# A change to a kernel

A Trainium2 kernel in raw Bass. Each change is traced through the code before it is run; then its result is given, and at the end why.

## The inputs

From the reference program:

~~~python
D_MODEL = 1024
BATCH = 1
SEQ = 512
DEPTH = 2
N_MIXERS = 2
N_RET_LAYERS = (DEPTH + 1) // 2
N_GDN_LAYERS = DEPTH // 2
RET_HEADS = 4
RET_QK_DIM = D_MODEL // RET_HEADS
RET_V_DIM = 2 * D_MODEL // RET_HEADS
RET_QK_W = RET_HEADS * RET_QK_DIM
RET_V_W = RET_HEADS * RET_V_DIM
RET_IN_W = 2 * RET_QK_W + 2 * RET_V_W
RET_CHUNK = 128
ROPE_BASE = 10000.0
GDN_HEADS = 8
GDN_K_DIM = D_MODEL // GDN_HEADS
GDN_V_DIM = D_MODEL // GDN_HEADS
GDN_QK_W = GDN_HEADS * GDN_K_DIM
GDN_V_W = GDN_HEADS * GDN_V_DIM
GDN_CONV_CH = 2 * GDN_QK_W + GDN_V_W
GDN_IN_W = GDN_CONV_CH + GDN_V_W + 2 * GDN_HEADS
GDN_CHUNK = 64
CONV_WIDTH = 4
D_FF = 4 * D_MODEL
EPS = 1e-6
kernel_name = "hybrid_retention_gated_deltanet_trunk"
_drawn_inputs = setup_inputs
def setup_inputs(seed: int = 0) -> dict:
    key = jax.random.key(seed)
    ks = jax.random.split(key, 16)
    nr, nd = N_RET_LAYERS, N_GDN_LAYERS
    nrm = jax.random.normal
    x = nrm(ks[0], (BATCH, SEQ, D_MODEL), jnp.float32)
    norm_gains = 1.0 + 0.02 * nrm(ks[1], (DEPTH, 4, D_MODEL), jnp.float32)
    ret_w_in = nrm(ks[2], (nr, D_MODEL, RET_IN_W), jnp.float32) * D_MODEL ** -0.5
    ret_gn_gain = 1.0 + 0.02 * nrm(ks[3], (nr, RET_V_W), jnp.float32)
    ret_w_out = nrm(ks[4], (nr, RET_V_W, D_MODEL), jnp.float32) * RET_V_W ** -0.5
    gdn_w_in = nrm(ks[5], (nd, D_MODEL, GDN_IN_W), jnp.float32) * D_MODEL ** -0.5
    gdn_conv_w = nrm(ks[6], (nd, CONV_WIDTH, GDN_CONV_CH), jnp.float32) * CONV_WIDTH ** -0.5
    gdn_a_log = jnp.log(jax.random.uniform(ks[7], (nd, GDN_HEADS), jnp.float32, 1.0, 16.0))
    dt = jnp.exp(jax.random.uniform(ks[8], (nd, GDN_HEADS), jnp.float32,
                                    float(np.log(1e-3)), float(np.log(1e-1))))
    gdn_dt_bias = dt + jnp.log(-jnp.expm1(-dt))
    gdn_norm_gain = 1.0 + 0.02 * nrm(ks[9], (nd, GDN_V_DIM), jnp.float32)
    gdn_w_out = nrm(ks[10], (nd, GDN_V_W, D_MODEL), jnp.float32) * GDN_V_W ** -0.5
    mlp_w_up = nrm(ks[11], (DEPTH, D_MODEL, D_FF), jnp.float32) * D_MODEL ** -0.5
    mlp_w_down = nrm(ks[12], (DEPTH, D_FF, D_MODEL), jnp.float32) * D_FF ** -0.5
    return {"x": x, "norm_gains": norm_gains,
            "ret_w_in": ret_w_in, "ret_gn_gain": ret_gn_gain, "ret_w_out": ret_w_out,
            "gdn_w_in": gdn_w_in, "gdn_conv_w": gdn_conv_w, "gdn_a_log": gdn_a_log,
            "gdn_dt_bias": gdn_dt_bias, "gdn_norm_gain": gdn_norm_gain, "gdn_w_out": gdn_w_out,
            "mlp_w_up": mlp_w_up, "mlp_w_down": mlp_w_down}
def setup_inputs(seed=0):
    import zlib
    import numpy as np
    out = dict(_drawn_inputs(seed))
    spreads = {}
    factors = {}
    for name, (base, spread) in spreads.items():
        noise = np.random.default_rng([zlib.crc32(name.encode()), seed]).standard_normal(out[name].shape)
        drawn = base * np.exp(spread * noise) if base else spread * noise
        out[name] = __import__('jax').numpy.asarray(drawn.astype(out[name].dtype))
    for name, factor in factors.items():
        out[name] = (out[name] * factor).astype(out[name].dtype)
    return out
~~~

## The kernel

This version passes the check below. Parts that the changes do not touch are left out, as marked.

~~~python
from contextlib import ExitStack
import numpy as np
import concourse.bass as bass
from concourse import mybir
F32 = mybir.dt.float32
F32R = mybir.dt.float32r
U8 = mybir.dt.uint8
BF16 = mybir.dt.bfloat16
ALU = mybir.AluOpType
ACT = mybir.ActivationFunctionType
AX = mybir.AxisListType
P = 128
D = 1024
T = 512
KT = D // P
TT = T // P
FF = 4 * D
EPS = 1e-6
RH, RQK, RV = 4, D // 4, 2 * D // 4
# ... lines 20 to 22 left out
CONV = 4
# ... lines 24 to 53 left out
    def tile(self, name, shape, dtype, at=None):
        size = int(np.prod(shape[1:])) * {U8: 1, BF16: 2}.get(dtype, 4)
        if at is None:
            at = self.place(size)
        return self.nc.alloc_sbuf_tensor_at(name, list(shape), dtype, offset=at)
def hybrid_trunk(nc, x, norm_gains, ret_w_in, ret_gn_gain, ret_w_out, gdn_w_in, gdn_conv_w, gdn_a_log,
                 gdn_dt_bias, gdn_norm_gain, gdn_w_out, mlp_w_up, mlp_w_down, rope_c, decay_c, square_c,
                 join_c, out):
    plan = Plan(nc)
    KB = 1024
    resid = plan.tile("resid", [P, TT, D], F32)
    act_at = plan.place(32 * KB)
    act_hi = plan.tile("act_hi", [P, KT, T], F32R, act_at)
    act_lo = plan.tile("act_lo", [P, KT, T], F32R, act_at + 16 * KB)
    w_raw = plan.tile("w_raw", [P, 2, CK, GC], F32)
    w_hi = plan.tile("w_hi", [P, 2, CK, GC], F32R)
    w_lo = plan.tile("w_lo", [P, 2, CK, GC], F32R)
    gains_at = plan.place(8 * KB)
    gains = plan.tile("gains", [P, 2, D], F32, gains_at)
    square = plan.tile("square", [P, 3, P], F32)
    ident, tri, ones = (square[:, n, :] for n in range(3))
    dump_at = plan.place(2 * KB)
    dump = plan.tile("dump", [P, D], BF16, dump_at)
    stat = plan.tile("stat", [P, 12, TT], F32)
    SS_MIX, ROOT_MIX, SS_RES, ROOT_RES, NEWTON, RSTD_MIX, RSTD_RES, EPS_COL, SS_HALF, HALF_EPS = \
        0, 1, 2, 3, 4, 7, 8, 9, 10, 11
    eps = stat[:, EPS_COL, 0:1]
    big_at = plan.place(0)
    def big(name, shape, dtype, kb):
        made = plan.tile(name, shape, dtype, big_at + int(kb * KB))
        size = int(np.prod(shape[1:])) * {U8: 1, BF16: 2}.get(dtype, 4)
        assert big_at + int(kb * KB) + size <= nc.sbuf_usable_end
        return made
    normed = big("normed", [P, 2, D], F32, 64)
    mix = big("mix", [P, TT, D], F32, 80)
    qk_t = big("qk_t", [P, 2 * KT, T], F32, 0)
    v_tm = big("v_tm", [P, TT, 2 * D], F32, 32)
    gate = big("gate", [P, TT, 2 * D], F32, 64)
    rope_tmp = big("rope_tmp", [P, 4, T], F32, 64)
    rope = big("rope", [P, 2, T], F32, 72)
# ... lines 94 to 99 stand in the diff
    hid_hi = big("hid_hi", [P, HALF_TILES, T], F32R, 0)
    hid_lo = big("hid_lo", [P, HALF_TILES, T], F32R, 32)
    relu = big("relu", [P, 4, T], F32, 64)
    side_hi = [big(f"side_hi{n}", [P, CK, GC], F32R, 8 * n) for n in range(4)]
    side_lo = [big(f"side_lo{n}", [P, CK, GC], F32R, 32 + 8 * n) for n in range(4)]
    HI = [w_hi[:, 0, :, :], w_hi[:, 1, :, :]] + [t[:, :, :] for t in side_hi]
# ... lines 106 to 133 left out
    ct = plan.tile("ct", [P, 16, UNITS], F32, dump_at)
    inv_t = plan.tile("inv_t", [P, UNITS, P], F32, act_at)
    inv = plan.tile("inv", [P, UNITS // 2, P], F32, act_at + 16 * KB)
    half_prod = plan.tile("half_prod", [P, UNITS // 2, P], F32, act_at + 24 * KB)
    k_grown = plan.tile("k_grown", [P, UNITS // 2, P], F32, act_at + 24 * KB)
    states = [plan.tile(f"state{n}", [P, GH, P], F32, act_at + (16 + 12 * n) * KB) for n in range(2)]
    o_sq = plan.tile("o_sq", [P, GH, P], F32, act_at + 20 * KB)
    v_new = plan.tile("v_new", [P, GH, P], F32, act_at + 24 * KB)
    block_x = plan.tile("block_x", [P, BLOCK, BLOCK], F32, gains_at)
# ... lines 143 to 146 left out
    tall = lambda b: b[:, :].rearrange("p (k t) -> p k t", k=4)
# ... lines 148 to 155 left out
    RET_QK, RET_V, RET_G, RET_OUT = take(4, 2), take(4, 2), take(4, 2), take(2, 4)
    MLP = [take_mlp()]
    GDN_K, GDN_V, GDN_Q, GDN_Z, GDN_OUT = (take(2, 2) for _ in range(5))
    MLP.append(take_mlp())
    CHUNKS = count[1]
    FIRST_CHUNK = [0, MLP[0][0][0][1], GDN_K[1], MLP[1][0][0][1]]
# ... lines 162 to 164 left out
    with ExitStack() as ctx:
        bank = [ctx.enter_context(nc.psum_tensor(f"bank{n}", [P, T], F32)) for n in range(8)]
        sems = {}
        def sem(name):
            if name not in sems:
                sems[name] = ctx.enter_context(nc.semaphore(name))
            return sems[name]
        def y_bank(n):
            return bank[n if n < 4 else 4 + n % 4]
# ... lines 174 to 184 left out
            def link(self, ins):
                self.n += 1
                ins.then_inc(self.sem, 1)
                self.eng.wait_ge(self.sem, self.n)
# ... lines 189 to 191 left out
        chunk_used = sem("chunk_used")
        bank_full = sem("bank_full")
        emptied = sem("emptied")
# ... lines 195 to 234 left out
        def _(pool):
            def low_part(raw, before, slot, pieces=1):
                for half in range(2):
                    pool.wait_ge(w_high, before + (half + 1))
                    for n in range(pieces):
                        k = half * CK // 2 + n
                        kt = slice(k, k + CK // 2 // pieces)
                        done = nc.gpsimd.tensor_tensor(LO[slot][:, kt, :], w_raw[:, raw, kt, :],
                                                       HI[slot][:, kt, :].bitcast(F32), ALU.subtract)
                    done.then_inc(w_ready, 1)
            def low_parts(first, last):
                with pool.Fori(first // 2, last // 2) as i:
                    for s in range(2):
                        low_part(s, i * 4 + 2 * s, s)
            def low_side(c, slot, pieces=1):
                low_part(c % 2, 2 * c, slot, pieces)
            def low_head(b):
                c = FIRST_CHUNK[b]
                for j in (0, 1, 2, 3):
                    low_side(c + j, HEAD_SLOTS[b][j])
            def norm_share(b):
                for m in range(2):
                    if b:
                        pool.wait_ge(sem("residual_done"), TT * (b - 1) + m + 1)
                        pool.wait_ge(sem("acts_transposed"), TT * (b - 1) + m + 3)
                    else:
                        pool.wait_ge(sem(f"x_landed{m}"), 16)
                    pool.wait_ge(sem("gains_landed"), GAINS_LANDED[b])
                    share = normed[:, m, GC:2 * GC]
                    nc.gpsimd.tensor_tensor(share, resid[:, m, GC:2 * GC], gains[:, 1, GC:2 * GC], ALU.mult)\
# ... lines 265 to 271 stand in the diff
            low_head(1)
            low_parts(FIRST_CHUNK[1] + 4, FIRST_CHUNK[2] - 2)
            low_side(FIRST_CHUNK[2] - 2, TAIL_SLOTS[2])
            low_side(FIRST_CHUNK[2] - 1, TAIL_SLOTS[3])
            norm_share(2)
            low_side(GDN_K[1], 0)
            low_side(GDN_K[1] + 1, 1)
            pool.wait_ge(bank_full, 4 * GDN_K[0])
# ... lines 280 to 283 left out
            low_parts(GDN_K[1] + 4, GDN_Q[1])
# ... lines 285 to 294 left out
            def grow_q(first, last):
                for h in range(first, last):
# ... lines 297 to 301 left out
            pool.wait_ge(bank_full, 4 * GDN_OUT[0])
# ... lines 303 to 307 left out
            for i in (2, 3):
                q = slice(i * BLOCK, (i + 1) * BLOCK)
# ... lines 310 to 339 left out
        def _(pe):
# ... lines 341 to 344 left out
            def part(c, j, parity, chunks, m, features_out, a_hi, a_lo, tokens=slice(0, T), fresh=False, slot=None):
                hi, lo = HI[j % 2 if slot is None else slot], LO[j % 2 if slot is None else slot]
                mm = slice(m * P, (m + 1) * P)
                dst = bank[4 * parity + m][:, tokens] if features_out else bank[4 * parity + m][:, :]
                for kt in range(CK):
                    if fresh and kt % (CK // 2) == 0:
                        pe.wait_ge(w_ready, c * 2 + (2 * j + 1 + kt // (CK // 2)))
                    k = j * CK + kt
                    ends = (k == 0, k == chunks * CK - 1)
                    if features_out:
                        done = three(dst, hi[:, kt, mm], lo[:, kt, mm], a_hi[:, k, tokens], a_lo[:, k, tokens], *ends)
                    else:
                        done = three(dst, a_hi[:, k, mm], a_lo[:, k, mm], hi[:, kt, :], lo[:, kt, :], *ends)
                return done
            def group(c, parity, chunks, features_out, a_hi, a_lo, aside={}, tiles=None):
                for j in range(chunks):
                    if tiles is not None:
                        pe.wait_ge(tiles[0], tiles[1] + CK * (j + 1))
                    for m in range(4):
                        done = part(c, j, parity, chunks, m, features_out, a_hi, a_lo, fresh=m == 0)
                        if j == chunks - 1:
                            done.then_inc(bank_full, 1)
                        elif m == 3:
                            done.then_inc(chunk_used, 1)
                        if (j, m) in aside:
                            aside[j, m]()
            def turn_tile(b, m):
                if b and m < 2:
                    pe.wait_ge(emptied, 4 * (NEXT_GROUP[b] - 1))
# ... lines 374 to 381 left out
            def last_group(norm, start, a_hi, a_lo):
                g0, c0, _ = start
                c = c0 + 2
                pe.wait_ge(emptied, 4 * g0)
                for m, j in ((0, 0), (1, 0), (0, 1), (1, 1), (2, 0), (3, 0), (2, 1), (3, 1)):
# ... lines 387 to 389 left out
                    if j:
                        done.then_inc(bank_full, 1)
                    elif m == 3:
                        done.then_inc(chunk_used, 1)
            def tail(norm, start, a_hi, a_lo):
                g0, c0, _ = start
                c = c0 + 4
                def one(m, j):
                    done = part(c, j, 1, 4, m, False, a_hi, a_lo, fresh=m == 0, slot=TAIL_SLOTS[j])
                    if j == 3:
                        done.then_inc(bank_full, 1)
                    elif m == 3:
                        done.then_inc(chunk_used, 1)
                pe.wait_ge(emptied, 4 * g0)
# ... lines 404 to 419 left out
            def groups(start, n, chunks, features_out, a_hi, a_lo):
                g0, c0, _ = start
                if g0:
                    pe.wait_ge(emptied, 4 * (g0 - 1))
                def pair(i):
                    group(i * (2 * chunks) + c0, 0, chunks, features_out, a_hi, a_lo)
                    if g0 or i:
                        pe.wait_ge(emptied, i * 8 + 4 * g0)
                    group(i * (2 * chunks) + (c0 + chunks), 1, chunks, features_out, a_hi, a_lo)
                if n == 2 or not g0:
                    for i in range(n // 2):
                        if i:
                            pe.wait_ge(emptied, i * 8 + 4 * (g0 - 1))
                        pair(i)
                    return
                with pe.Fori(0, n // 2) as i:
                    pair(i)
                    pe.wait_ge(emptied, i * 8 + 4 * (g0 + 1))
            def begin(b, between=None, within=None):
                c = FIRST_CHUNK[b]
                slots = HEAD_SLOTS[b]
                early, late = slice(0, 2 * P), slice(2 * P, T)
# ... lines 442 to 444 left out
                elif b == 3:
                    turn_tile(b, 1)
                pe.wait_ge(sem("act_low"), 2 * (TT * b + 2))
                for j in range(2):
                    for m in range(4):
                        part(c, j, 0, 2, m, True, act_hi, act_lo, early, fresh=m == 0, slot=slots[j])
                turn_tile(b, 2)
                if b:
                    pe.wait_ge(emptied, 4 * NEXT_GROUP[b])
                for j in range(2):
                    for m in range(4):
                        part(c + 2, j, 1, 2, m, True, act_hi, act_lo, early, fresh=m == 0, slot=slots[2 + j])
# ... lines 457 to 461 left out
                for g in range(2):
                    for j in range(2):
                        for m in range(4):
                            done = part(c + 2 * g, j, g, 2, m, True, act_hi, act_lo, late, slot=slots[2 * g + j])
                            if j:
                                done.then_inc(bank_full, 1)
                        if j == 0:
                            done.then_inc(chunk_used, 1)
                        if within and (g, j) == (0, 0):
                            within()
            def rest(start, n):
                g0, c0, _ = start
                for i in range(2, n):
# ... lines 475 to 486 stand in the diff
                        done.then_inc(sem("scored"), 1)
                scores(0)
# ... lines 489 to 509 stand in the diff
                        done = pe.transpose(y_bank(n)[:, f * P:(f + 1) * P],
                                            gate[:, m, h * RV + f * P:h * RV + (f + 1) * P], ident)
                    done.then_inc(sem("y_transposed"), 1)
            def mlp(layer):
                for half, (up, down) in enumerate(MLP[layer]):
                    if half:
                        groups(up, 4, 2, True, act_hi, act_lo)
                    else:
                        begin(2 * layer + 1)
                        rest(up, 4)
                    g0, c0, _ = down
                    pe.wait_ge(emptied, 4 * (g0 - 1))
                    group(c0, 0, 4, False, hid_hi, hid_lo, tiles=(sem("hid_low"), HALF_TILES * (2 * layer + half)))
                    if half:
                        tail(2 * layer + 2, down, hid_hi, hid_lo)
                    else:
                        pe.wait_ge(emptied, 4 * g0)
                        group(c0 + 4, 1, 4, False, hid_hi, hid_lo)
            def unit(t, u):
                return t[:, u // TT, u % TT * P:(u % TT + 1) * P]
            def drained(gi):
# ... lines 531 to 537 left out
                if gi == 5:
                    pe.wait_ge(sem("kq_squared"), 2 * GH)
                    pe.wait_ge(emptied, 4 * GDN_Z[0])
            def turn(src, h, b, done):
                for n in range(TT):
                    last = pe.transpose(bank[b][:, n * P:(n + 1) * P], src[:, h, n * P:(n + 1) * P], ident)
                last.then_inc(sem(done), 1)
            def turn_k(first):
                pe.wait_ge(emptied, 4 * GDN_V[0])
# ... lines 547 to 553 left out
            def turn_q(first):
                pe.wait_ge(emptied, 4 * GDN_Z[0])
# ... lines 556 to 560 left out
            def turn_v(first):
                pe.wait_ge(emptied, 4 * (GDN_Q[0] + 1))
# ... lines 563 to 594 left out
            def triangles(first):
# ... lines 596 to 598 left out
                for i in range(2):
                    if first % 4 == 0:
                        pe.wait_ge(emptied, 4 * (g - 1) + 2 * i + 2)
# ... lines 602 to 604 left out
            def delta_projections():
# ... lines 606 to 625 left out
                for gi, (start, features_out, aside) in enumerate((
# ... lines 627 to 633 left out
                    pe.wait_ge(emptied, 4 * (start[0] + p - 1))
# ... lines 635 to 641 left out
            def delta_rule():
                pe.wait_ge(emptied, 4 * GDN_OUT[0])
# ... lines 644 to 696 left out
                for n in range(TT):
# ... lines 698 to 712 left out
                    for q in range(2):
# ... lines 714 to 727 left out
                        for r in range(4):
                            h = 4 * q + r
                            u = h * TT + n
                            cols = slice(r * P, (r + 1) * P)
# ... lines 732 to 746 left out
            def first_gdn_out():
                c = GDN_OUT[1]
                pe.wait_ge(sem("o_out"), 2 * TT)
                for m, j in ((0, 0), (1, 0), (2, 0), (0, 1), (3, 0), (1, 1), (2, 1), (3, 1)):
# ... lines 751 to 753 left out
                    done = part(c, j, 0, 2, m, False, go_hi, go_lo, fresh=m == 0)
                    if j:
                        done.then_inc(bank_full, 1)
                    elif m == 3:
                        done.then_inc(chunk_used, 1)
            pe.wait_ge(sem("const_landed"), 16)
            begin(0)
# ... lines 761 to 767 stand in the diff
            delta_projections()
            delta_rule()
            first_gdn_out()
            last_group(3, GDN_OUT, go_hi, go_lo)
            mlp(1)
        @block.scalar
        def _(act):
            chain = Chain(act, "act_step")
            def high(raw, slot=None):
                for half in range(2):
                    kt = slice(half * CK // 2, (half + 1) * CK // 2)
                    act.activation(HI[raw if slot is None else slot][:, kt, :], w_raw[:, raw, kt, :], ACT.Copy)\
# ... lines 780 to 783 left out
            def splits(start, i, chunks, first=1, last=None):
                g0, c0, u0 = start
                for j in range(first, (last or chunks) + 1):
                    act.wait_ge(w_landed[j % 2], i * (8 * chunks) + 16 * ((c0 + j) // 2 + 1))
                    if j == 1:
                        if g0 or not isinstance(i, int) or i:
                            act.wait_ge(bank_full, i * 4 + 4 * g0)
                    else:
                        act.wait_ge(chunk_used, i * (chunks - 1) + (u0 + j - 1))
                    high(j % 2)
            def empty(start, i, p, m, dst, func=ACT.Copy):
                act.wait_ge(bank_full, i * 4 + (4 * start[0] + m + 1))
                act.activation(dst, bank[4 * p + m][:, :], func).then_inc(emptied, 1)
# ... lines 797 to 801 left out
            def root(m, ss, to, bias, done):
                act.activation(stat[:, to, m:m + 1], stat[:, ss, m:m + 1], ACT.Sqrt, scale=1.0 / D, bias=bias)\
                    .then_inc(sem(done), 1)
            def sum_squares(src, m, where):
                chain.link(act.activation(dump[:, 0:src.shape[-1]], src, ACT.Square, accum_out=stat[:, where, m:m + 1]))
            def tail_splits(start):
                g0, c0, u0 = start
                act.wait_ge(chunk_used, u0 + 3 + 1)
                split_one(c0 + 4 + 2, TAIL_SLOTS[2])
                split_one(c0 + 4 + 3, TAIL_SLOTS[3])
            def half_squares(b):
                for m in range(TT):
                    act.wait_ge(emptied, 4 * (NEXT_GROUP[b] - 2) + m + 1)
# ... lines 815 to 817 left out
            def mix_root(b, m):
                if b == 0:
                    return
                act.wait_ge(emptied, 4 * (NEXT_GROUP[b] - 1) + m + 1)
# ... lines 822 to 847 left out
            def third_split(start):
                g0, c0, u0 = start
                act.wait_ge(chunk_used, u0 + 1)
                split_one(c0 + 4, 0)
            def norms(b, ready):
# ... lines 853 to 862 left out
                if b:
                    act.wait_ge(chunk_used, ready)
# ... lines 865 to 868 left out
                if b == 3:
                    act.wait_ge(bank_full, 4 * NEXT_GROUP[b])
# ... lines 871 to 873 left out
                if b == 2:
                    act.wait_ge(bank_full, 4 * NEXT_GROUP[b])
# ... lines 876 to 884 left out
            chain.link(act.activation(stat[:, ROOT_MIX, 0:1], eps, ACT.Sqrt))
# ... lines 886 to 891 left out
            for i in range(4):
                if i == 1:
                    act.wait_ge(bank_full, 4)
                    split_one(5, 1)
                elif i:
# ... lines 897 to 906 left out
            with act.Fori(0, 2) as i2:
                for p in range(2):
                    i = i2 * 2 + p
                    splits(RET_G, i, 2)
                    for m in range(4):
                        empty(RET_G, i, p, m, gate[:, m, bass.ds(i * GC, GC)], ACT.Silu)
            act.dma_start(decay[:, :, :], decay_c).then_inc(sem("decay_landed"), 16)
# ... lines 914 to 935 stand in the diff
            tail_splits(RET_OUT)
            norms(1, RET_OUT[2] + 3 + 3)
            def mlp(layer):
                def up_group(i, p):
                    if half or isinstance(i, int) and i > 2:
                        splits(up, i, 2)
                    elif i == 1:
                        act.wait_ge(bank_full, 4 * up[0] + 4)
                        split_one(up[1] + 5, 1)
                    elif i == 2:
# ... lines 946 to 965 left out
                splits(down, 1, 4, last=1)
# ... lines 967 to 985 left out
            act.activation(ba_hi[:, :, 0:2 * GH], ba_raw[:, :, :], ACT.Copy).then_inc(sem("ba_high"), 1)
# ... lines 987 to 991 left out
            def begin_taps(gi, m):
                start, dest, tile0 = order[gi // 2]
                p = gi % 2
                act.wait_ge(bank_full, 4 * (start[0] + p) + m + 1)
                act.activation(dest[:, 4 * p + m, :], bank[4 * p + m][:, :], ACT.Copy,
                               scale=conv_w[:, CONV - 1, tile0 + 4 * p + m:tile0 + 4 * p + m + 1])\
                    .then_inc(sem("taps_begun"), 1)
            def silu(gi):
                for m in range(4):
                    act.wait_ge(emptied, 4 * (order[gi // 2][0][0] + gi % 2) + m + 1)
# ... lines 1002 to 1018 left out
            def tri_exps(first):
                for h in (first, first + 1):
                    act.wait_ge(sem("tri_rows"), h + 1)
                    b = (0 if h < 4 else 4) + 2 * (h % 2)
                    for n in range(TT):
                        u = h * TT + n
                        done = act.activation(attn[:, u, :], bank[b][:, n * P:(n + 1) * P], ACT.Exp,
                                              bias=col[:, NEG_GCUM, u:u + 1])
# ... lines 1027 to 1042 left out
            for gi in range(8):
                start, p = (GDN_K, GDN_V, GDN_Q, GDN_Z)[gi // 2], gi % 2
                if gi == 1:
                    act.wait_ge(bank_full, 4 * GDN_K[0] + 4)
# ... lines 1047 to 1049 left out
                elif gi == 0:
# ... lines 1051 to 1055 left out
                    act.activation(conv_w[:, :, :].rearrange("p j k -> p (j k)"), bank[5][:, 2 * P:2 * P + rows],
                                   ACT.Copy).then_inc(sem("small_out"), 1)
# ... lines 1058 to 1075 left out
                if gi == 7:
                    act.wait_ge(sem("kq_x_made"), 2)
                    act.activation(ct[:, 3, :], ct[:, 1, :], ACT.Sqrt).then_inc(sem("kq_rooted"), 1)
# ... lines 1079 to 1110 left out
                if gi == 2:
                    act.wait_ge(sem("kq_x_made"), 1)
                    act.activation(ct[:, 2, :], ct[:, 0, :], ACT.Sqrt).then_inc(sem("kq_rooted"), 1)
            def k_back(h):
                act.wait_ge(sem("k_turned"), h + 1)
                act.activation(gk[:, h, :], bank[h % 2][:, :], ACT.Copy).then_inc(sem("k_turned_out"), 1)
# ... lines 1117 to 1122 left out
            for i in range(2):
                q = slice(i * BLOCK, (i + 1) * BLOCK)
                act.activation(inv_t[q, :, q], flipped[q, :, :], ACT.Copy).then_inc(sem("low_seeded"), 1)
# ... lines 1126 to 1134 left out
            for batch in range(2):
                heads = range(4 * batch, 4 * batch + 4)
                for level in range(len(LEVELS)):
                    for r in range(4):
                        act.wait_ge(sem("inv_turned"), step + r + 1)
                        act.activation(inv[:, 4 * r:4 * r + 4, :], tall(bank[r]), ACT.Copy)\
                            .then_inc(sem("inv_placed"), 1)
                    for r in range(4):
                        act.wait_ge(sem("prod_made"), step + r + 1)
                        act.activation(half_prod[:, 4 * r:4 * r + 4, :], tall(bank[r]), ACT.Copy)\
                            .then_inc(sem("prod_out"), 1)
                    step += 4
                for r, h in enumerate(heads):
                    act.wait_ge(sem("w_made"), h + 1)
                    act.activation(w_t[:, h * TT:(h + 1) * TT, :], tall(bank[r]), ACT.Copy, scale=-1.0)\
                        .then_inc(sem("w_out"), 1)
            outs = gv[:, :, :].rearrange("p h (n e) -> p h n e", n=TT)
            def high_out(n):
                act.wait_ge(sem("o_turned"), n + 1)
                for half in range(2):
                    act.activation(go_hi[:, 4 * half:4 * half + 4, n * P:(n + 1) * P], tall(bank[6 + half]),
                                   ACT.Copy).then_inc(sem("o_high"), 1)
            def root_out(n):
                act.wait_ge(sem("o_summed"), n + 1)
                act.activation(on[:, n, 1, :], on[:, n, 0, :], ACT.Sqrt, scale=1.0 / P, bias=eps)\
# ... lines 1160 to 1173 left out
            splits(GDN_OUT, 1, 2, last=1)
            half_squares(3)
            norms(3, GDN_OUT[2] + 2)
            act.wait_ge(sem("normed"), 4 * TT)
            act.wait_ge(sem("normed_share"), 8)
            load_gains(4)
            mlp(1)
        @block.vector
# ... lines 1182 to 1194 stand in the diff
                link(dve.tensor_scalar(t[2], t[2], -0.5, 1.5, ALU.mult, ALU.add))
                return dve.tensor_tensor(out_, t[1], t[2], ALU.mult)
            def col_of(n, m):
                return stat[:, n, m:m + 1]
            def first_half(b, more):
                g0 = NEXT_GROUP[b] - 2
                dve.wait_ge(sem("gains_landed"), GAINS_LANDED[b])
                dve.wait_ge(emptied, 4 * g0)
                for m in range(TT):
                    take_out(b, 0, m, more)
                for m in range(TT):
                    dve.wait_ge(sem("half_squared"), TT * (b - 1) + m + 1)
                    dve.tensor_scalar(col_of(HALF_EPS, m), col_of(SS_HALF, m), 1.0 / D, EPS, ALU.mult, ALU.add)\
# ... lines 1208 to 1210 left out
            def take_out(b, p, m, more):
                dve.wait_ge(bank_full, 4 * (NEXT_GROUP[b] - 2 + p) + m + 1)
                dst = mix[:, m, p * GC:(p + 1) * GC]
                if more:
                    dve.tensor_tensor(dst, dst, bank[4 * p + m][:, :], ALU.add).then_inc(emptied, 1)
                else:
                    dve.tensor_copy(dst, bank[4 * p + m][:, :]).then_inc(emptied, 1)
            def mix_rstd(b, m):
                dve.wait_ge(sem("mix_rooted"), TT * (b - 1) + m + 1)
                link(inv_root(col_of(SS_MIX, m), col_of(ROOT_MIX, m), lambda n: col_of(NEWTON + n, m),
                              col_of(RSTD_MIX, m), 1.0 / D, col_of(HALF_EPS, m)))
            def add_mix(b, m):
                dve.wait_ge(sem("half_gained"), TT * b)
                low, high = slice(0, GC), slice(GC, 2 * GC)
                dve.scalar_tensor_tensor(resid[:, m, low], mix[:, m, low], col_of(RSTD_MIX, m), resid[:, m, low],
                                         ALU.mult, ALU.add).then_inc(sem("residual_low"), 1)
                link(dve.scalar_tensor_tensor(mix[:, m, high], mix[:, m, high], col_of(RSTD_MIX, m), gains[:, 0, high],
                                              ALU.mult, ALU.mult))
                dve.tensor_tensor(resid[:, m, high], resid[:, m, high], mix[:, m, high], ALU.add)\
                    .then_inc(sem("residual_done"), 1)
            def norm_tile(b, m):
# ... lines 1232 to 1234 left out
                inv_root(col_of(SS_RES, m), col_of(ROOT_RES, m), lambda n: col_of(NEWTON + n, m),
# ... lines 1236 to 1244 left out
            def low_acts(b, m):
                for first, n, src in turned_pieces(m):
                    if first % 4 == 0:
                        dve.wait_ge(sem("act_high"), 2 * (TT * b + m) + first // 4 + 1)
                    where = (slice(None), slice(first, first + n), slice(m * P, (m + 1) * P))
# ... lines 1250 to 1280 left out
            dve.memset(stat[:, :, :], EPS).then_inc(sem("eps_set"), 1)
# ... lines 1282 to 1285 left out
            for n in range(KT):
                dve.wait_ge(emptied, 2 * n + 2)
# ... lines 1288 to 1292 left out
                dve.tensor_tensor(x1, rope_tmp[:, 0, :], rope_tmp[:, 1, :], ALU.subtract)
                dve.tensor_tensor(x2, rope_tmp[:, 2, :], rope_tmp[:, 3, :], ALU.add).then_inc(sem("roped"), 1)
                dve.wait_ge(sem("roped"), n + 1)
            dve.wait_ge(sem("gn_gain_landed"), 16)
            with dve.Fori(0, 4) as i:
                for m in range(TT):
                    dve.wait_ge(emptied, i * 4 + (4 * RET_G[0] + m + 1))
                    g = gate[:, m, bass.ds(i * GC, GC)]
# ... lines 1301 to 1304 left out
            def decayed(h):
                for i in range(TT):
                    dve.wait_ge(sem("scored"), TT * h + i + 1)
                    if h >= 2:
                        dve.wait_ge(sem("attended"), TT * (h - 1))
                    dve.tensor_tensor(score[:, h % 2, i, i * P:T], bank[i][:, 0:T - i * P],
                                      decay[:, h, 0:T - i * P], ALU.mult).then_inc(sem("decayed"), 1)
# ... lines 1312 to 1319 stand in the diff
                    decayed(h + 1)
                for m in range(TT):
                    n = TT * h + m
# ... lines 1323 to 1339 stand in the diff
                for half, (up, down) in enumerate(MLP[layer]):
                    base = HALF_TILES * (2 * layer + half)
                    with dve.Fori(0, 4) as i:
                        for m in range(4):
                            dve.wait_ge(emptied, i * 4 + (4 * up[0] + m + 1))
                            dve.tensor_tensor(relu_sq[:, m, :], relu[:, m, :], relu[:, m, :], ALU.mult)\
# ... lines 1346 to 1350 left out
                            dve.tensor_tensor(hid_lo[:, bass.ds(i * 4 + m, 1), :], relu_sq[:, m:m + 1, :],
                                              hid_hi[:, bass.ds(i * 4 + m, 1), :].bitcast(F32), ALU.subtract)\
# ... lines 1353 to 1357 left out
            dve.tensor_tensor(ba_lo[:, :, 0:2 * GH], ba_raw[:, :, :], ba_hi[:, :, 0:2 * GH].bitcast(F32), ALU.subtract)\
# ... lines 1359 to 1367 left out
            def columns_before():
# ... lines 1369 to 1371 left out
                link(dve.tensor_tensor(units_of(ct[:, 4, :]), by_unit(ba_cols, GH), spread(head_rows[:, 0, :]), ALU.add))
                link(dve.tensor_scalar(ct[:, 9, :], ct[:, 4, :], -1.0, None, ALU.mult))
                dve.tensor_tensor(ct[:, 1, :], ct[:, 9, :], ct[:, 4, :], ALU.min).then_inc(sem("cols_a"), 1)
            def columns_between():
                dve.wait_ge(sem("cols_b"), 2)
                dve.tensor_scalar(ct[:, 5, :], ct[:, 3, :], 1.0, None, ALU.add).then_inc(sem("cols_c"), 1)
                dve.wait_ge(sem("cols_c"), 1)
            def columns_after():
                link(dve.tensor_scalar(ct[:, 10, :], ct[:, 2, :], 1.0, None, ALU.add))
# ... lines 1381 to 1398 left out
            def convolve(gi):
                start, dest, tile0 = order[gi // 2]
                p = gi % 2
                for m in range(4):
# ... lines 1403 to 1410 left out
                    step.then_inc(emptied, 1)
# ... lines 1412 to 1486 left out
            dve.wait_ge(bank_full, 4 * GDN_OUT[0])
# ... lines 1488 to 1492 left out
            for batch in range(2):
                heads = range(4 * batch, 4 * batch + 4)
                for level in range(len(LEVELS)):
                    for r, h in enumerate(heads):
                        n_joined += 1
                        dve.wait_ge(sem("seconds_made"), n_joined)
                        dve.copy_predicated(inv_t[:, h * TT:(h + 1) * TT, :],
                                            join[:, level:level + 1, :].broadcast_to([P, TT, P]),
                                            tall(bank[4 + r])).then_inc(sem("joined"), 1)
# ... lines 1502 to 1511 left out
            def sum_outputs(n):
                dve.wait_ge(sem("o_squared"), n + 1)
                dve.tensor_reduce(on[:, n, 0, :], o_sq[:, :, :], AX.X, ALU.add).then_inc(sem("o_summed"), 1)
# ... lines 1515 to 1521 left out
            def low_out(n):
                for half in range(2):
                    dve.wait_ge(sem("o_high"), 2 * n + half + 1)
                    where = (slice(None), slice(4 * half, 4 * half + 4), slice(n * P, (n + 1) * P))
                    dve.tensor_tensor(go_lo[where], tall(bank[6 + half]), go_hi[where].bitcast(F32), ALU.subtract)\
                        .then_inc(sem("o_low"), 1)
            for n in range(TT):
# ... lines 1529 to 1541 left out
                for q in range(2):
                    hs = slice(4 * q, 4 * q + 4)
                    if n < TT - 1:
                        dve.wait_ge(sem("state_full"), 2 * n + q + 1)
                        if n == 0:
                            dve.tensor_copy(states[0][:, hs, :], tall(bank[4 + q])).then_inc(sem("state_made"), 1)
# ... lines 1548 to 1585 left out
~~~

## The check

Each version is built for the chip and then run in the instruction-level simulator with its race detector on. The run must end, and the outputs must be finite and agree with the reference within bounds. A version can fail by a data race, a semaphore race, a deadlock, NaN or inf, wrong values, a read of memory that it has not written, or a refusal by the build. The simulator fills memory that was never written with NaN and refuses most reads of bytes that still belong to an earlier tile.

## Change 1, to the kernel above

~~~diff
--- before.py
+++ after.py
@@ -94,6 +94,7 @@
     score = plan.tile("score", [P, 2, TT, T], F32, act_at)
     decay = plan.tile("decay", [P, RH, T], F32, act_at + 16 * KB)
     bn = plan.tile("bn", [P, RH * TT, 16], F32, act_at + 24 * KB)
+    centred = plan.tile("centred", [P, 3, RV], F32, act_at + 26 * KB)
     BN_MEAN, BN_VAR, BN_ROOT, BN_NEWTON, BN_RSTD = 6, 7, 8, 9, 12
     y_hi = big("y_hi", [P, VT, T], F32R, 0)
     y_lo = big("y_lo", [P, VT, T], F32R, 32)
@@ -265,7 +266,13 @@
                         .then_inc(sem("share_gained"), 1)
             norm_share(0)
             low_head(0)
-            low_parts(4, FIRST_CHUNK[1] - 2)
+            low_parts(4, RET_OUT[1] + 2)
+            for n in range(RH * TT):
+                h, m = n // TT, n % TT
+                pool.wait_ge(sem("y_centred"), n + 1)
+                y = gate[:, m, h * RV:(h + 1) * RV]
+                nc.gpsimd.tensor_tensor(y, y, centred[:, n % 3, :], ALU.mult).then_inc(sem("y_gated"), 1)
+            low_parts(RET_OUT[1] + 2, FIRST_CHUNK[1] - 2)
             low_side(FIRST_CHUNK[1] - 2, TAIL_SLOTS[2])
             low_side(FIRST_CHUNK[1] - 1, TAIL_SLOTS[3])
             norm_share(1)
@@ -475,12 +482,12 @@
                     pe.wait_ge(emptied, 4 * (g0 + i - 1))
                     group(c0 + 2 * i, i % 2, 2, True, act_hi, act_lo)
             def retention():
-                pe.wait_ge(emptied, 4 * RET_OUT[0])
+                pe.wait_ge(emptied, 4 * (RET_OUT[0] - 1))
                 pe.wait_ge(sem("roped"), KT)
                 def scores(h):
-                    if h:
-                        pe.wait_ge(sem("decayed"), TT * h)
                     for i in range(TT):
+                        if h:
+                            pe.wait_ge(sem("decayed"), TT * (h - 1) + i + 1)
                         for d in range(2):
                             done = pe.matmul(bank[i][:, 0:T - i * P], qk_t[:, KT + 2 * h + d, i * P:(i + 1) * P],
                                              qk_t[:, 2 * h + d, i * P:T], start=d == 0, stop=d == 1)
@@ -489,21 +496,24 @@
                 for h in range(RH):
                     if h + 1 < RH:
                         scores(h + 1)
-                    else:
-                        pe.wait_ge(sem("decayed"), TT * RH)
+                    pe.wait_ge(emptied, 4 * RET_OUT[0])
                     for j in range(TT):
+                        pe.wait_ge(sem("decayed"), TT * h + j + 1)
                         if h:
-                            pe.wait_ge(sem("y_gated"), TT * (h - 1) + j + 1)
+                            pe.wait_ge(sem("y_centred"), TT * (h - 1) + j + 1)
                         for i in range(j + 1):
                             done = pe.matmul(bank[4 + j][:, :], score[:, h % 2, i, j * P:(j + 1) * P],
                                              v_tm[:, i, h * RV:(h + 1) * RV], start=i == 0, stop=i == j)
                         done.then_inc(sem("attended"), 1)
-                turn_y(0, 8)
+                        if h == RH - 1 and j == 1:
+                            pe.wait_ge(sem("decayed"), TT * RH)
+                            turn_y(0, 4)
             def turn_y(first, last):
                 for n in range(first, last):
                     h, m = n // TT, n % TT
                     pe.wait_ge(sem("y_scaled"), n + 1)
-                    pe.wait_ge(sem("y_gated"), min(n + 9, RH * TT))
+                    if n >= 4:
+                        pe.wait_ge(sem("y_centred"), min(n + 9, RH * TT))
                     if n >= 8:
                         pe.wait_ge(sem("y_low"), n - 3)
                     for f in range(4):
@@ -761,7 +771,7 @@
             rest(RET_QK, 4)
             groups(RET_V, 8, 2, False, act_hi, act_lo)
             retention()
-            group(RET_OUT[1], 0, 4, False, y_hi, y_lo, {(0, 1): lambda: turn_y(8, 12), (0, 3): lambda: turn_y(12, 16)},
+            group(RET_OUT[1], 0, 4, False, y_hi, y_lo, {(0, 0): lambda: turn_y(4, 8), (0, 2): lambda: turn_y(8, 12), (1, 0): lambda: turn_y(12, 16)},
                   tiles=(sem("y_low"), 0))
             tail(1, RET_OUT, y_hi, y_lo)
             mlp(0)
@@ -914,22 +924,34 @@
             act.wait_ge(sem("gate_gained"), 4 * TT)
             load_gains(1)
             splits(RET_OUT, 0, 4, last=1)
+            def centre(n):
+                act.wait_ge(sem("varied"), n + 1)
+                act.activation(bn[:, n, BN_ROOT:BN_ROOT + 1], bn[:, n, BN_VAR:BN_VAR + 1], ACT.Sqrt, bias=eps)\
+                    .then_inc(sem("gn_rooted"), 1)
+                if n >= 3:
+                    act.wait_ge(sem("y_gated"), n - 2)
+                act.activation(centred[:, n % 3, :], bank[4 + n % TT][:, :], ACT.Identity, scale=-1.0,
+                               bias=bn[:, n, BN_MEAN:BN_MEAN + 1]).then_inc(sem("y_centred"), 1)
+            def scale_y(n):
+                h, m = n // TT, n % TT
+                act.wait_ge(sem("gn_inverted"), n + 1)
+                act.wait_ge(sem("y_gated"), n + 1)
+                y = gate[:, m, h * RV:(h + 1) * RV]
+                act.activation(y, y, ACT.Copy, scale=bn[:, n, BN_RSTD:BN_RSTD + 1]).then_inc(sem("y_scaled"), 1)
+            def high_y(first, last):
+                for n in range(first, last):
+                    h, m = n // TT, n % TT
+                    act.wait_ge(sem("y_transposed"), n + 1)
+                    act.activation(y_hi[:, 4 * h:4 * h + 4, m * P:(m + 1) * P], tall(y_bank(n)), ACT.Copy)\
+                        .then_inc(sem("y_high"), 1)
             for n in range(RH * TT + 1):
                 if n < RH * TT:
-                    act.wait_ge(sem("varied"), n + 1)
-                    act.activation(bn[:, n, BN_ROOT:BN_ROOT + 1], bn[:, n, BN_VAR:BN_VAR + 1], ACT.Sqrt, bias=eps)\
-                        .then_inc(sem("gn_rooted"), 1)
+                    centre(n)
                 if n:
-                    h, m = (n - 1) // TT, (n - 1) % TT
-                    act.wait_ge(sem("gn_inverted"), n)
-                    y = gate[:, m, h * RV:(h + 1) * RV]
-                    act.activation(y, y, ACT.Copy, scale=bn[:, n - 1, BN_RSTD:BN_RSTD + 1])\
-                        .then_inc(sem("y_scaled"), 1)
-            for n in range(RH * TT):
-                h, m = n // TT, n % TT
-                act.wait_ge(sem("y_transposed"), n + 1)
-                act.activation(y_hi[:, 4 * h:4 * h + 4, m * P:(m + 1) * P], tall(y_bank(n)), ACT.Copy)\
-                    .then_inc(sem("y_high"), 1)
+                    scale_y(n - 1)
+                if n == RH * TT - 2:
+                    high_y(0, 4)
+            high_y(4, RH * TT)
             splits(RET_OUT, 0, 4, first=2)
             splits(RET_OUT, 1, 4, last=1)
             half_squares(1)
@@ -1182,13 +1204,13 @@
         def _(dve):
             chain = Chain(dve, "dve_step")
             link = chain.link
-            def inv_root(x, root, temp, out_, scale=1.0, add=EPS):
+            def inv_root(x, root, temp, out_, scale=1.0, add=EPS, sign=1):
                 t = [temp(n) for n in range(3)]
                 dve.tensor_scalar(t[0], x, scale, add, ALU.mult, ALU.add)
                 link(dve.reciprocal(t[1], root))
                 if x.shape[-1] == 1:
                     link(dve.tensor_scalar(t[2], t[0], t[1], t[1], ALU.mult, ALU.mult))
-                    link(dve.tensor_scalar(t[2], t[2], -0.5, 1.5, ALU.mult, ALU.add))
+                    link(dve.tensor_scalar(t[2], t[2], -0.5 * sign, 1.5 * sign, ALU.mult, ALU.add))
                     return dve.tensor_scalar(out_, t[2], t[1], None, ALU.mult)
                 link(dve.tensor_tensor(t[2], t[0], t[1], ALU.mult))
                 link(dve.tensor_tensor(t[2], t[2], t[1], ALU.mult))
@@ -1312,8 +1334,15 @@
             def inverted(n):
                 dve.wait_ge(sem("gn_rooted"), n + 1)
                 inv_root(bn[:, n, BN_VAR:BN_VAR + 1], bn[:, n, BN_ROOT:BN_ROOT + 1],
-                         lambda t: bn[:, n, BN_NEWTON + t:BN_NEWTON + t + 1], bn[:, n, BN_RSTD:BN_RSTD + 1])\
+                         lambda t: bn[:, n, BN_NEWTON + t:BN_NEWTON + t + 1], bn[:, n, BN_RSTD:BN_RSTD + 1], sign=-1)\
                     .then_inc(sem("gn_inverted"), 1)
+            def low_y(first, last):
+                for n in range(first, last):
+                    h, m = n // TT, n % TT
+                    dve.wait_ge(sem("y_high"), n + 1)
+                    where = (slice(None), slice(4 * h, 4 * h + 4), slice(m * P, (m + 1) * P))
+                    dve.tensor_tensor(y_lo[where], tall(y_bank(n)), y_hi[where].bitcast(F32), ALU.subtract)\
+                        .then_inc(sem("y_low"), 1)
             decayed(0)
             for h in range(RH):
                 if h + 1 < RH:
@@ -1323,17 +1352,10 @@
                     dve.wait_ge(sem("attended"), n + 1)
                     link(dve.bn_stats(bn[:, n, 0:6], bank[4 + m][:, :]))
                     dve.bn_aggr(bn[:, n, BN_MEAN:BN_VAR + 1], bn[:, n, 0:6]).then_inc(sem("varied"), 1)
-                    dve.wait_ge(sem("varied"), n + 1)
-                    y = gate[:, m, h * RV:(h + 1) * RV]
-                    dve.scalar_tensor_tensor(y, bank[4 + m][:, :], bn[:, n, BN_MEAN:BN_MEAN + 1], y,
-                                             ALU.subtract, ALU.mult).then_inc(sem("y_gated"), 1)
                     inverted(n)
-            for n in range(RH * TT):
-                h, m = n // TT, n % TT
-                dve.wait_ge(sem("y_high"), n + 1)
-                where = (slice(None), slice(4 * h, 4 * h + 4), slice(m * P, (m + 1) * P))
-                dve.tensor_tensor(y_lo[where], tall(y_bank(n)), y_hi[where].bitcast(F32), ALU.subtract)\
-                    .then_inc(sem("y_low"), 1)
+                    if n == RH * TT - 2:
+                        low_y(0, 4)
+            low_y(4, RH * TT)
             first_half(1, False)
             norms(1)
             def mlp(layer):
~~~

### Trace

1. Hunks in order.
 - `centred`, [P, 3, RV] F32, is placed at `act_at + 26 * KB`.
 - Pool splits its `low_parts` run at `RET_OUT[1] + 2` and gains a 16-trip loop on `y_centred`/`y_gated`.
 - PE `retention` starts one group earlier, waits `decayed` per tile and `y_centred` instead of `y_gated`, and runs `turn_y(0, 4)` inside head 3 after j == 1.
 - `turn_y` waits `y_centred` for n >= 4 only. The RET_OUT asides become turns 4-8, 8-12 and 12-16.
 - ACT gets `centre`, `scale_y`, `high_y`, with `high_y(0, 4)` at n == 14.
 - DVE `inv_root` gains `sign`. `inverted` uses -1, `low_y(0, 4)` runs at n == 14, and the gating op and the DVE wait on `varied` go.

2. Does `centred` collide in the act region? It takes 3*512*4 = 6 KiB, so 26 to 32 KiB. `decay` is [4,512] F32, 16 to 24 KiB; `bn` is 16*16*4 = 1 KiB, 24 to 25 KiB. The bytes belonged to `act_lo`. The first `centre` needs `varied` 1, hence `attended` 1, which PE signals after its projections, and the skill page on TensorE says matmuls start and complete in program order. No clash.

3. Is the early start of scores safe? Takes of (4,2) three times give RET_OUT[0] = 12 and RET_OUT[1] = 24. `emptied` 44 covers groups 0 to 10; group 10 has parity 0, banks 0-3, where scores write. Group 11 uses banks 4-7, and `pe.wait_ge(emptied, 4 * RET_OUT[0])` (48) precedes the first attention matmul. `scores(1)`, i = 0 waits `decayed` 1, which is the read of bank 0. `scores(3)`, i = 3 waits 12. These hold.

4. Score slots: attention h, j reads `score[:, h % 2, i, ...]` for i <= j and waits `decayed` 4h+j+1: 1 at (0,0), 7 at (1,2), 16 at (3,3). DVE rewrites slot h % 2 only past `attended` 4(h-1), so head h-2 is complete. Closed.

5. Banks 4-7: the skill page on PSUM says two engines on one bank and quadrant collide, reads included. DVE `bn_stats` n reads bank 4+m, then `varied` n+1 lets ACT read it in `centre`, and DVE moves to the next bank. PE at (1,0) waits `y_centred` 1 and at (3,3) waits 12, so the earlier head's bank has been read by both.

6. Pool ring: `centred[:, n % 3]` at n = 3 waits `y_gated` 1, at n = 15 waits 13, the slot's previous reader. Pool reads after `y_centred` n+1. Its operands are all in SBUF. `scale_y(n)` waits `y_gated` n+1. The gate was completed by DVE, and ACT waited `gate_gained` first. Ordered.

7. Weights: `low_parts(4, 26)` needs highs of chunks up to 25. ACT's `splits(RET_OUT, 0, 4, last=1)` makes 25 before its loop, so Pool reaches the new loop without needing later ACT work. `low_parts(26, 30)` follows, with even bounds.

8. Sign: `centre` gives mean - x. `inv_root` gives (0.5*t - 1.5)*r, the negative of rstd. The product is (x - mean)*gate*rstd. The removed DVE wait on `varied` is covered by `gn_rooted` n+1, which ACT raises only after `varied` n+1. Values agree.

9. Does the early turn deadlock? PE at h = 3, j = 1 waits `decayed` 16 (DVE did `decayed(3)` before head 2's statistics) and `y_scaled` 1..4, from ACT trips 1..4, long available. ACT at n = 14 waits `y_transposed` 1..4, raised before PE's j = 2, and `varied` 15 comes from j = 2. DVE at n = 14 waits `y_high` 1..4. No cycle.

10. Which bytes do the early results overwrite? `y_hi` is at big 0, over `qk_t`. `high_y(0)` follows `y_transposed` 1, and PE ran `scores(3)` before that transpose, so the last read of `qk_t` is past. Fine.

11. `y_lo = big("y_lo", [P, VT, T], F32R, 32)` lies at the same offset as `v_tm = big("v_tm", [P, TT, 2 * D], F32, 32)`. One k of `y_lo` is 512*4 = 2 KiB; `v_tm[:, 0, :]` is 8 KiB. Tiles n = 0..3 write k = 0..3, all columns, which is exactly `v_tm[:, 0, :]`; k = 3 is `v_tm[:, 0, 1536:2048]`. Is that still to be read? Head 3, j = 3 runs i = 0..3 over `v_tm[:, i, h * RV:(h + 1) * RV]`, and i = 0 is those very bytes.

12. What orders `low_y(0, 4)` after that matmul? At n = 14 DVE has waited `attended` 15, which is head 3, j = 2. It then waits `gn_rooted` 15 and `y_high` 1..4. `y_high` comes from ACT after `y_transposed` 1..4, raised before j = 2, and after `scale_y(13)`, which needs `gn_inverted` 14 and `y_gated` 14. None derives from `attended` 16, which DVE waits only at n = 15, after `low_y(0, 4)`. In the other direction, PE's j = 3 waits `decayed` 16 and `y_centred` 12, and neither follows `low_y`. The old code ran all its subtractions after the n = 15 trip, past `attended` 16. So the DVE write of `y_lo[:, 3, ...]` and the PE read of `v_tm[:, 0, 1536:2048]` are unordered.

13. Remaining places. `turn_y(4, 8)` waits `y_centred` 13..16, freeing banks 4-7. Turn n = 8 waits `y_low` 5, the last read of bank 4; n = 15 waits 12. With CK = 4, inferred from the shapes, the first RET_OUT part waits `y_low` 4, so banks 0-3 have been read. Chunk 26 is split after `high_y(4, 16)`, which only needs asides placed no later than (1, 0). No hang.

14. Weighing: the banks, ring, sign and waits hold. The fault is the early `low_y(0, 4)`, one attention tile too soon over `v_tm` tile 0. PE's j = 3 may often finish first in time, so values may come out right, but nothing orders the accesses. The forecast is a report from the race detector on SBUF, of PE's read against DVE's write.

Verdict before the run: it fails with a data race (chance of passing: 6 in 100).

### Result

The version failed with a data race.

~~~text
RaceCondition: Single-core race (core 0)
WRITE(y_lo_71) without proper synchronization with prior op READ(v_tm_62) which is PE instruction #1461, but this WRITE is only synchronized with PE instructions through #1460.
Prior Instruction I-2059 :  PE Matmult wait:S[y_centred]>=12 out=[dt.float32@bank7_set:[[512, 128], [1, 512]]] in=[dt.float32@v_tm_62_set+1536:[[8192, 128], [1, 512]], dt.float32@score_66_set+2432:[[4096, 128], [1, 128]]] start_tensor_calc=True stop_tensor_calc=False tile_size=(128, 128) tile_position=(0, 0) 
Current Instruction I-10352 : DVE TensorTensor wait:S[y_high]>=1 out=[dt.float32r@y_lo_71_set:[[8192, 128], [512, 4], [1, 128]]] in=[dt.float32@bank0_set:[[512, 128], [1, 512]], dt.float32@y_hi_70_set:[[8192, 128], [512, 4], [1, 128]]] op=AluOpType.subtract  update:S[y_low]++1
~~~

## Trying a fix

Steps 11 and 12 found this: the WRITE of `y_lo` is tile 0 of `low_y(0, 4)`, and PE #1461, reading `v_tm` at +1536, opens head 3's j = 3. A repair can put `attended` 16 before that call; waiting there keeps the early turn.

~~~diff
--- before.py
+++ after.py
@@ -1355,4 +1355,5 @@
                     inverted(n)
                     if n == RH * TT - 2:
+                        dve.wait_ge(sem("attended"), RH * TT)
                         low_y(0, 4)
             low_y(4, RH * TT)
~~~

`attended` 16 is raised by the last matmul of j = 3, so every read of `v_tm` precedes all `y_lo` writes. The new risk is a cycle: that matmul needs `decayed` 16, `y_centred` 12 and `y_scaled` 4, all due without `low_y`, so PE reaches it. Later turns and `y_low` counts keep their order. A second fault in left-out lines remains possible, but looks unlikely. Chance of passing: 90 in 100.

The patched version passed the check.

The run confirms that the missing order on `attended` 16 was the only fault that the check met in change 1, though the patched version was not run on a chip. The patch cures it: all four early tiles write into the bytes still to be read by the first matmul of j = 3. `attended` 16 also stands after the three matmuls that follow it, which read other bytes of `v_tm`, so a count raised by that first matmul would have been enough. It gives up only the overlap of those subtractions with head 3's j = 3; `turn_y(0, 4)` stays early.

## Why change 1 failed

What decides is that two tiles placed on the same bytes need, where different engines access them, an order through semaphores between one's last reader of the bytes that the other writes and that write. The overlap comes from the code; that engines run in parallel and synchronize only through semaphores is in the Trainium skill's architecture page. Before the change, DVE's place after the whole head loop supplied that order. On a chip, a DVE write landing first would feed wrong values to the matmul (not run).

The trace in hindsight. Step 12 decided it, on the overlap found in step 11. Step 13 rested on `CK = 4`, inferred because its definition is left out. The patched version keeps the `centred` ring, the sign change, the early scores, the early turn and the aside order, so in its pass the check met no fault in those parts and no hang.

To carry over. When a stage that writes a buffer sharing bytes with another is moved earlier, list the last readers of those bytes and check that the writer is ordered after each of them, for example by a count that the reader raises or, for a compute reader, one that a later compute instruction of its engine raises, not by the count before.
